# A change to a kernel

A Trainium2 kernel in raw Bass. Each change is traced through the code before it is run; then its result is given, and at the end why.

## The inputs

From the reference program:

~~~python
D_MODEL = 1024
BATCH = 1
SEQ = 512
DEPTH = 4
CHUNK = 64
QBLOCK = 128
ROPE_THETA = 10000.0
EPS = 1e-6
N_MIXERS = 3
N_A = (DEPTH + 2) // 3
N_B = (DEPTH + 1) // 3
N_C = DEPTH // 3
A_WIDTH = D_MODEL
CONV_WIDTH = 3
B_HEADS = 16
B_HEAD_DIM = 64
B_WIDTH = B_HEADS * B_HEAD_DIM
IDX_HEADS = 8
IDX_DIM = 64
IDX_ROPE_DIM = 32
TOPK_MAX = 256
B_IN_COLS = 4 * B_WIDTH + IDX_HEADS * IDX_DIM + IDX_DIM + IDX_HEADS
C_HEADS = 16
C_Q_LORA = 384
C_KV_LORA = 256
C_NOPE = 64
C_ROPE = 32
C_V = 64
C_QK = C_NOPE + C_ROPE
C_WIDTH = C_HEADS * C_V
C_IN_COLS = C_Q_LORA + C_KV_LORA + C_ROPE + C_WIDTH
DEPTH_2 = 1
CTX_LEN = 256
GRID_W = 64
NA_HEADS = 8
HEAD_DIM = 64
NA_WIDTH = NA_HEADS * HEAD_DIM
NA_WIN_ROWS = 8
NA_WIN_COLS = 16
GM_GROUPS = 8
GM_CHUNK = 128
GM_WIDTH = D_MODEL // 2
GM_GROUP_DIM = GM_WIDTH // GM_GROUPS
PEER_HEADS = 8
PEER_N_KEYS = 128
PEER_EXPERTS = PEER_N_KEYS * PEER_N_KEYS
PEER_TOPK = 16
PEER_QDIM = 256
PEER_HALF = PEER_QDIM // 2
PEER_BLOCK = 128
def setup_inputs(seed=0):
    out = dict(first_inputs(seed))
    for name, value in second_inputs(seed + 1).items():
        if name != "x":
            out[name + "_2"] = value
    return out
def setup_inputs(seed=0):
    import zlib
    import numpy as np
    out = dict(_drawn_inputs(seed))
    spreads = {}
    factors = {'a_conv_b': 2.838,
     'b_norm': 4.298,
     'b_q_norm': 8.0,
     'b_k_norm': 8.0,
     'c_norm': 8.0,
     'c_q_lat_norm': 8.0,
     'c_kv_lat_norm': 8.0,
     'c_q_norm': 8.0,
     'c_k_norm': 8.0,
     'ctx_2': 8.0,
     'c_ctx_2': 5.755,
     'ada_b_2': 4.896,
     'norm1_g_2': 28.963,
     'norm2_g_2': 200.0,
     'na_rpb_2': 200.0,
     'gm_ln_g_2': 200.0,
     'gm_bs_2': 64.0,
     'w_proj_a_2': 3.868,
     'final_g_2': 180.287,
     'peer_u_2': 2.773}
    for name, (base, spread) in spreads.items():
        noise = np.random.default_rng([zlib.crc32(name.encode()), seed]).standard_normal(out[name].shape)
        drawn = base * np.exp(spread * noise) if base else spread * noise
        out[name] = __import__('jax').numpy.asarray(drawn.astype(out[name].dtype))
    for name, factor in factors.items():
        out[name] = (out[name] * factor).astype(out[name].dtype)
    return out
~~~

## The kernel

This version passes the check below. Parts that the changes do not touch are left out, as marked.

~~~python
import concourse.bass as bass
from concourse import mybir
from contextlib import ExitStack
P = 128
D = 1024
S = 512
KT = D // P
NT = S // P
SLOT = 4096
NEG = -1.0e30
TAKEN = -3.0e38
EPS = 1e-6
# ... lines 13 to 16 left out
C_HEADS, C_NOPE, C_ROPE = 16, 64, 32
C_QK = C_NOPE + C_ROPE
C_Q_LORA, C_KV_LORA = 384, 256
# ... lines 20 to 32 left out
FIRST = {}
# ... lines 34 to 41 left out
CHUNK = {}
# ... lines 43 to 51 left out
FILL = {"b": 0, "c": 1, "a1": 9, "d1": 10, "d2": 11}
# ... lines 53 to 71 left out
ROUND = {}
# ... lines 73 to 77 left out
COLS = {}
# ... lines 79 to 84 left out
N_COLS = _n
CONST = {}
# ... lines 87 to 91 left out
N_CONST = _n
ROWS = {"b_qk": (0, 128), "c_qk": (128, 192), "gm_ln": (320, 512)}
N_ROWS = 832
def build(nc, wstream, cols_d, const_d, rows_d, pos_d, x_d, ctx_d, rpb_d, ws_d, out_d):
# ... lines 96 to 104 left out
    with ExitStack() as ctx:
        def sb(name, shape, dt=f32):
            return ctx.enter_context(nc.sbuf_tensor(name, shape, dt))
        def sem(name):
            return ctx.enter_context(nc.semaphore(name))
        ring = sb("ring", [P, 2, SLOT])
        xF = sb("xF", [P, KT, S])
        with ExitStack() as under:
            rest = under.enter_context(nc.sbuf_tensor("rest", [P, KT, S], f32r))
        hF = sb("hF", [P, KT, S])
        cols = sb("cols", [P, N_COLS])
        const = sb("const", [P, N_CONST])
        rows = sb("rows", [P, N_ROWS])
        posi = sb("posi", [P, NT], i32)
        posf = sb("posf", [P, NT])
        trig = sb("trig", [P, 4, NT, 32])
        rs = sb("rs", [P, 2, S])
# ... lines 122 to 139 left out
        d_rounded = rounded("d_rounded", 20480, KT, S)
# ... lines 141 to 151 left out
        work = sb("work", [P, WORK])
        bank = ctx.enter_context(nc.psum_tensor("bank", [P, 8, 512], f32))
        def area(at, *shape):
            n = 1
            for k in shape:
                n *= k
            assert at + n <= WORK, (at, n)
            flat = work[:, at:at + n]
            if len(shape) == 1:
                return flat
            names = "abcd"[:len(shape)]
            return flat.rearrange("p (" + " ".join(names) + ") -> p " + " ".join(names),
                                  **{k: v for k, v in zip(names, shape)})
        def col(name, k=0, n=1):
            return cols[:, COLS[name][0] + k:COLS[name][0] + k + n]
        def cst(name):
            return const[:, CONST[name][0]:CONST[name][0] + CONST[name][1]]
# ... lines 169 to 175 stand in the diff
        own = {e: sem(f"{e}_own_order") for e in ("act", "dve", "pool")}
        sems = {}
        def signal(name):
            if name not in sems:
                sems[name] = sem(name)
            return sems[name]
        class Order:
            def __init__(self, eng, name):
                self.eng, self.sem, self.n = eng, own[name], 0
            def __call__(self, ins):
                ins.then_inc(self.sem, 1)
                self.n = self.n + 1
                self.eng.wait_ge(self.sem, self.n)
# ... lines 189 to 204 left out
        def shaped(out, src):
            if len(out.shape) == 3:
                src = src.rearrange("p (h d) -> p h d", h=out.shape[1])
# ... lines 208 to 216 left out
        NORMS = ["a0", "b", "c", "a1", "d1", "d2", "final"]
        FUSED = NORMS[1:6]
        def first(i):
            return isinstance(i, int) and i == 0
# ... lines 221 to 232 left out
        squares = area(16384, KT, S)
# ... lines 234 to 279 left out
        b_att = Attention(B_FREE, 16384, 64, 2, 3,
                          lambda t, w: B_QK[:, t, w * P:(w + 1) * P],
                          lambda t, w: B_QK[:, t, 1024 + w * P:1024 + (w + 1) * P],
                          lambda t, h: B_V[:, t, h * 64:(h + 1) * 64],
                          B_Z, lambda qt, n: B_BIAS[:, qt, 0:n], 64 ** -0.5, "b")
        C_MASK = area(2048, S)
        C_ROW = area(2560, S)[0:2, :]
        FILL_ROW = area(24192, S)[0:2, :]
        c_att = Attention(C_FREE, 0, 96, 1, 2,
                          lambda t, w: C_QKT[:, t, w, :], lambda t, w: C_QKT[:, t, 16 + w, :],
                          lambda t, h: C_VT[:, t, h * 64:(h + 1) * 64],
                          C_Z, lambda qt, n: C_MASK[:, S - n:S], C_QK ** -0.5, "c")
        GV_TAKEN = 26
# ... lines 293 to 314 left out
        silu_c = small[:, 480:496]
# ... lines 316 to 355 left out
                    ends.append(("d_q_ready", r) if t < tiles - 1 else ("parts_used", c))
            return ends
# ... lines 358 to 368 stand in the diff
                sp.dma_start(ring[:, n % 2, 0:k], wstream[FIRST[name] + m][:, 0:k]).then_inc(slot_full[n % 2], 16)
                if (name, m) == ("a_out1", 0):
                    for v in range(3):
                        qc, kc = (0, 16, 48)[v], CONST["colmask"][0] + (0, 8, 32)[v]
                        for r in range(8):
                            sp.dma_start(D_MASK[16 * r:16 * r + 16, v, :], const_d[qc:qc + 16, kc:kc + 32])\
                                .then_inc(signal("n_mask_in"), 16)
                if (name, m) == ("d_ga", 0):
                    sp.wait_ge(signal("d_q_taken"), 18)
                    sp.dma_start(v_rows.rearrange("(t p) n -> p t n", p=P), D_VR).then_inc(signal("n_rows_out"), 16)
                if (name, m) == ("d_pb", 0):
                    sp.wait_ge(signal("n_rows_out"), 16)
                    sp.wait_ge(signal("parts_used"), CHUNK["d_pa"])
# ... lines 382 to 387 left out
            def reload(v):
                p = v % 2
                if v < 2:
                    sp.wait_ge(signal(f"spilled{p}"), U_SLOTS // 2 * 16)
                    for st in range(2):
                        sp.wait_ge(signal(f"g_stored{st}"), S // GT // 2 * 16)
                else:
                    sp.wait_ge(signal("w_lo_made"), 4 * (v - 2) + 4)
# ... lines 396 to 400 left out
            for s in range(2 * U_SLOTS):
                p, v = s % 2, s - U_SLOTS
                sp.wait_ge(slot_used[p], (peer + s) // 2)
                if v < 0:
                    sp.dma_start(ring[:, p, :], wstream[peer + 16 * (s // 8) + s % 8]).then_inc(slot_full[p], 16)
                else:
                    at = peer + 16 * (v // 8) + 8
                    sp.dma_start(ring[:, p, :].rearrange("p (k n) -> p k n", k=KT),
                                 wstream[at:at + KT].rearrange("k p n -> p k n")[:, :, v % 8 * 512:v % 8 * 512 + 512])\
                        .then_inc(slot_full[p], 16)
# ... lines 411 to 414 left out
            for p in range(2):
                sp.wait_ge(slot_full[p], (peer // 2 + U_SLOTS) * 16)
                sp.wait_ge(signal(f"hidden_in{p}"), U_SLOTS // 2 * 16)
                sp.wait_ge(signal(f"gates_in{p}"), U_SLOTS // 2 * 16)
            for k in range(0, KT, 2):
                sp.wait_ge(signal("out_ready"), k + 2)
                sp.dma_start(out_d[:, k:k + 2, :], hF[:, k:k + 2, :]).then_inc(stored, 16)
            sp.wait_ge(stored, KT // 2 * 16)
# ... lines 423 to 469 stand in the diff
                made, taken, c0 = signal("parts_made"), ROUND[name], CHUNK[name]
                tiles = 8 * (tag == "a1")
                def body(i):
                    for p in range(2):
                        if not first(i):
                            pe.wait_ge(done, tiles + 2 * i + p - 1)
                        for j in range(4):
                            out, w = bank[:, 4 * p + j, :], chunk_parts(c0 + j, KT, P)
                            pe.wait_ge(made, c0 + 8 * i + 4 * p + j + 1)
                            opening = first(i) and p == 0 and j == 0
                            for k in range(KT):
                                if opening:
# ... lines 482 to 484 left out
                            for k in range(KT):
                                if opening:
                                    pe.wait_ge(rest_, taken + k + 1)
# ... lines 488 to 493 stand in the diff
            def project_features(name, c0, n0, hi, lo, opening=None, free=(), between=None):
                made, used = signal("parts_made"), signal("parts_used")
                for m in range(2):
                    if m < len(free):
                        pe.wait_ge(signal(free[m][0]), free[m][1])
                    for j in range(4):
                        c = c0 + 4 * m + j
# ... lines 501 to 503 left out
                        for k in range(KT):
                            if fresh:
                                pe.wait_ge(signal("rounded"), ROUND[opening] + k + 1)
                            pe.matmul(out, w[0][:, k, :], hi[:, k, :], start=(k == 0), stop=False)
                            pe.matmul(out, w[1][:, k, :], hi[:, k, :], start=False, stop=False)
                        for k in range(KT):
                            if fresh:
                                pe.wait_ge(signal("rest_made"), ROUND[opening] + k + 1)
# ... lines 512 to 517 left out
            def token_chunk(c, p, ks, k_last, width, hi, lo, ready, opening=None):
                w = chunk_parts(c, len(ks), width)
                pe.wait_ge(signal("parts_made"), c + 1)
                for k in ks:
                    if opening is not None:
                        pe.wait_ge(signal("rounded"), ROUND[opening] + k + 1)
# ... lines 524 to 527 left out
                if opening is not None:
                    pe.wait_ge(signal("rest_made"), ROUND[opening] + ks[-1] + 1)
                for t in range(NT):
# ... lines 531 to 535 left out
                    elif ks[-1] == k_last:
                        mm.then_inc(ready, 1)
            def project_index():
                c = CHUNK["b_idx"]
                for m, (width, per) in enumerate(((512, 2), (72, 4))):
                    for k in range(0, KT, per):
# ... lines 542 to 547 stand in the diff
                    pe.wait_ge(by_act, 8 * i + 4 * p - 4)
                    for q in range(4):
                        token_chunk(c0 + 8 * (i - 1) + 4 * p + q, p, range(2 * q, 2 * q + 2), KT - 1, 512, b_rounded, rest, ready)
# ... lines 551 to 572 left out
            def attention(a, modulated=()):
# ... lines 574 to 593 left out
                def turn(n):
# ... lines 595 to 627 left out
            def latents():
                turned = signal("lat_turned")
                pe.wait_ge(signal("lat_scaled"), 1)
                for k in range(5):
                    c0 = k * P if k < 3 else C_Q_LORA + C_ROPE + (k - 3) * P
# ... lines 633 to 646 left out
            def latent_inputs():
# ... lines 648 to 650 left out
                c = CHUNK["c_lat"]
                for m, (width, per) in enumerate(((416, 2), (256, 4))):
                    for k in range(0, KT, per):
# ... lines 654 to 659 stand in the diff
                latents()
                gate_chunk(CHUNK["c_z0"] + 2, 2)
# ... lines 662 to 685 left out
            def norm_context():
                sq, done = signal("ctx_squared"), signal("ctx_summed")
                pe.wait_ge(signal("conv_convolved"), 16)
                for k in range(KT):
                    pe.wait_ge(sq, k + 1)
                    mm = pe.matmul(bank[:, 4, 0:CTX], ones, D_HC[:, k, :], start=(k == 0), stop=(k == KT - 1))
                mm.then_inc(done, 1)
            def feature_group(out, w, hi, lo, tiles, opening=None):
                for k in tiles:
                    if opening is not None:
                        pe.wait_ge(signal("rounded"), opening + k + 1)
                    pe.matmul(out, w[0][:, k - tiles[0], :], hi[:, k, :], start=(k == tiles[0]), stop=False)
                    pe.matmul(out, w[1][:, k - tiles[0], :], hi[:, k, :], start=False, stop=False)
                for k in tiles:
                    if opening is not None:
                        pe.wait_ge(signal("rest_made"), opening + k + 1)
                    mm = pe.matmul(out, w[0][:, k - tiles[0], :], lo[:, k, :], start=False, stop=(k == tiles[-1]))
                return mm
            def second_inputs():
                made, used, ready, taken = (signal(x) for x in ("parts_made", "parts_used", "d_q_ready", "d_q_taken"))
                c, g, tiles = CHUNK["d_q"], 0, range(KT)
                def features(m):
                    nonlocal c, g
                    for j in range(4):
# ... lines 710 to 713 left out
                        mm = feature_group(bank[:, g % 8, :], w, d_rounded, rest, tiles, ROUND["d1"] if g == 0 else None)
                        g += 1
                        if m == 1:
# ... lines 717 to 720 left out
                                pe.wait_ge(taken, g - 7)
                            mm = feature_group(bank[:, g % 8, 0:CTX], w, ctx_rounded, ctx_rest, tiles)
# ... lines 723 to 728 stand in the diff
                    for q in range(4):
                        pe.wait_ge(made, c + 1)
                        w = chunk_parts(c, 2, 512)
                        for k in (2 * q, 2 * q + 1):
                            for n, (hi, lo, t) in enumerate(rows_):
# ... lines 734 to 766 left out
            def key_queries():
                for g in range(16):
                    c = CHUNK["d_wq"] + g
                    pe.wait_ge(signal("parts_made"), c + 1)
                    if g >= 8:
# ... lines 772 to 777 stand in the diff
                pe.wait_ge(signal("d_q_taken"), 42)
                pe.wait_ge(signal("ctx_and_ws_in"), 32)
# ... lines 780 to 783 left out
                meet()
# ... lines 785 to 790 left out
            def neighbourhood():
# ... lines 792 to 805 left out
                def turn(n):
# ... lines 807 to 900 left out
            def outputs():
# ... lines 902 to 906 left out
                def slot(i, p):
                    pe.wait_ge(split, U_SLOTS + 2 * i + p + 1)
                    for r in range(ROWS_S):
                        pe.wait_ge(weighted, 8 * i + 4 * p + r + 1)
                        for k in range(KT):
                            opening = first(i) and p == 0 and r == 0
# ... lines 913 to 927 left out
            def key_scores():
# ... lines 929 to 931 left out
                for g in range(16):
# ... lines 933 to 939 left out
                    mm.then_inc(ready if g < 15 else slot_used[p], 1)
# ... lines 941 to 968 left out
            norm("d2")
# ... lines 970 to 973 left out
            norm("final")
        @block.scalar
# ... lines 976 to 997 stand in the diff
                    tables()
                if tag in ("d1", "d2"):
                    c, before = (0, 0) if tag == "d1" else (24, KT)
                    out = d_rounded if tag == "d1" else h2_rounded
                    for k in range(KT):
                        act.wait_ge(signal("norm_scaled"), before + k + 1)
                        act.activation(out[:, k, :], hF[:, k, :], ACT.Identity, bias=ada[:, 0, c + k:c + k + 1])\
                            .then_inc(signal("rounded"), 1)
                    if tag == "d2":
                        for k in range(KT):
# ... lines 1008 to 1015 stand in the diff
            def round_input(tag):
                stage, out = {"a0": ("a_in0", h_parts[:, 0]), "b": ("b", b_rounded), "c": ("c", b_rounded),
                              "a1": ("a_in1", h_parts[:, 0])}[tag]
                for k in range(KT):
                    round_tile(stage, k, out[:, k, :], hF[:, k, :], "normed", KT * NORMS.index(tag) + k + 1)
            def conv_in(name):
                ready, done = signal("parts_used"), signal("conv_convolved")
                gate_c, gate_z = signal("conv_gate_c"), signal("conv_gate_z")
                before, c0 = 8 * (name == "a_in1"), CHUNK[name]
                def round_y(m):
                    act.wait_ge(done, before + m + 1)
                    act.activation(rest[:, m, :], work_y[:, m, :], ACT.Copy).then_inc(signal("rounded"), 1)
                def body(i):
                    for p in range(2):
                        m = 2 * i + p
                        act.wait_ge(ready, c0 + 4 * m + 1)
                        if not first(i):
                            act.wait_ge(done, before + m - 1)
                        act.activation(conv_c[:, p, :], bank[:, 4 * p, :], ACT.Copy).then_inc(gate_c, 1)
                        act.wait_ge(ready, c0 + 4 * m + 3)
# ... lines 1036 to 1049 left out
            def take_alone(name, dst, widths, per, flip=0):
                ready, by_act = signal(name + "_ready"), signal(name + "_by_act")
                for m, width in enumerate(widths):
                    for t in range(NT):
                        if t < 3:
                            act.wait_ge(ready, 3 * m + t + 1)
                        else:
                            act.wait_ge(signal("parts_used"), CHUNK[name] + per * (m + 1))
                        act.activation(*shaped(dst(m, t), bank[:, 4 * ((half(name, m) + flip) % 2) + t, 0:width]),
                                       ACT.Copy).then_inc(by_act, 1)
            def take_gate(name, chunk, dst, groups):
                for g, b in groups:
                    act.wait_ge(signal("parts_used"), CHUNK[chunk] + (g if chunk == "b_in" else g % 4) + 1)
                    act.activation(dst[:, g, :], bank[:, b, :], ACT.Silu).then_inc(signal(name + "_by_act"), 1)
# ... lines 1064 to 1073 left out
            def square_heads(x, sq, before):
# ... lines 1075 to 1077 left out
                for t in range(NT):
                    if t >= len(sq):
                        act.wait_ge(reduced, NT * before + t - len(sq) + 1)
                    act.activation(sq[t % len(sq)], x(t), ACT.Square).then_inc(squared, 1)
# ... lines 1082 to 1098 left out
            def attention(a):
# ... lines 1100 to 1107 left out
                def exps(n):
                    u, qt, size = n // NT % 2, n % NT, (n % NT + 1) * P
                    act.wait_ge(shifted, n + 1)
                    act.activation(a.p[:, qt, 0:size], a.p[:, qt, 0:size], ACT.Exp, scale=a.row_scale(n),
                                   bias=a.nm[:, u, qt:qt + 1],
# ... lines 1113 to 1154 left out
            def norm_context():
                sq, done, root = signal("ctx_squared"), signal("ctx_summed"), signal("ctx_root")
# ... lines 1157 to 1196 left out
            def neighbourhood():
                weighed, turned, moved = signal("n_weighed"), signal("n_p_turned"), signal("n_p_moved")
                shifted, summed = signal("n_shifted"), signal("n_summed")
                def exps(n):
# ... lines 1201 to 1203 left out
                    act.activation(D_P[:, n % 3, :], D_P[:, n % 3, :], ACT.Exp, scale=0.125,
                                   bias=st[:, 2, qt:qt + 1], accum_out=st[:, 3, qt:qt + 1]).then_inc(weighed, 1)
# ... lines 1206 to 1321 left out
            act.activation(silu_c, col("c", 0, 16), ACT.Silu).then_inc(signal("silu_c"), 1)
# ... lines 1323 to 1374 left out
            norm("final")
        @block.vector
        def _(dve):
# ... lines 1378 to 1389 stand in the diff
                    order(v.tensor_scalar(turns, ang, float(1 / (2 * 3.141592653589793)), None, ALU.mult))
                    order(v.tensor_scalar(turns, turns, magic, None, ALU.add))
                    order(v.tensor_scalar(turns, turns, magic, None, ALU.subtract))
                    for part in two_pi:
                        order(v.tensor_scalar(tmp, turns, part, None, ALU.mult))
                        order(v.tensor_tensor(ang, ang, tmp, ALU.subtract))
                    order(v.tensor_scalar(ang, ang, 3.1415925, -3.1415925, ALU.min, ALU.max))
                    v.tensor_copy(trig[:, c0 + 1, :, 0:n], ang).then_inc(signal("angles"), 1)
                    order(v.tensor_scalar(tmp, ang, -1.0, None, ALU.mult))
                    order(v.tensor_tensor(tmp, tmp, ang, ALU.max))
                    v.tensor_scalar(trig[:, c0, :, 0:n], tmp, -1.0, 1.5707963267948966, ALU.mult, ALU.add)\
                        .then_inc(signal("angles"), 1)
            def take_rest(stage, k, out, x, hi):
# ... lines 1403 to 1421 stand in the diff
                                  hF[:, k - late, :], h_parts[:, 0, k - late, :])
                    if k >= late and tag == "d1":
                        rest_shifted("d1", k - late, rest, d_rounded, 0)
                    if k >= late and tag == "d2":
# ... lines 1426 to 1433 stand in the diff
                                       in1=hi[:, k, :], op0=ALU.add, op1=ALU.subtract).then_inc(signal("rest_made"), 1)
            def conv_in(name, j):
                gate_c, gate_z, done = (signal("conv" + x) for x in ("_gate_c", "_gate_z", "_convolved"))
                ready, c0, taken = signal("parts_used"), CHUNK[name], ROUND["a_out" + name[-1]]
# ... lines 1438 to 1444 left out
                def body(i):
                    for p in range(2):
# ... lines 1447 to 1449 left out
                        if not first(i):
                            dve.wait_ge(done, 8 * j + m - 1)
                        dve.wait_ge(gate_c, 8 * j + m + 1)
                        dve.wait_ge(ready, c0 + 4 * m + 2)
# ... lines 1454 to 1457 left out
                        order(v.scalar_tensor_tensor(out=y, in0=u[:, 0:512], scalar=tap[0], in1=y,
                                                     op0=ALU.mult, op1=ALU.add))
                        dve.wait_ge(ready, c0 + 4 * m + 4)
                        order(v.tensor_tensor(y, y, bank[:, 4 * p + 3, :], ALU.mult))
                        dve.wait_ge(gate_z, 8 * j + m + 1)
                        v.tensor_tensor(work_y[:, m, :], y, conv_z[:, p, :], ALU.mult).then_inc(done, 1)
                        if p or not first(i):
                            rest_y(m - 1)
# ... lines 1466 to 1478 stand in the diff
                    for j in range(4):
                        k = 4 * m + j
# ... lines 1481 to 1489 stand in the diff
                    for t in (2, 3):
                        if t == 2:
# ... lines 1492 to 1494 left out
                        v.tensor_copy(*shaped(dst(m, t), bank[:, 4 * ((half(name, m) + flip) % 2) + t, 0:width]))\
# ... lines 1496 to 1516 left out
            def head_sums(sq, before, at):
                squared, reduced = signal("heads_squared"), signal("heads_reduced")
                for t in range(NT):
                    dve.wait_ge(squared, NT * before + t + 1)
                    v.reduce_sum(small[:, at + 16 * t:at + 16 * t + 16],
                                 sq(t).rearrange("p (h d) -> p h d", h=16), AX).then_inc(reduced, 1)
# ... lines 1523 to 1567 left out
            def attention(a, modulated=()):
# ... lines 1569 to 1571 left out
                def bias(n):
# ... lines 1573 to 1582 left out
                def scale(n):
# ... lines 1584 to 1634 left out
            def take_row(m, b, row):
                n = AT["ada", m]
                dve.wait_ge(slot_used[n % 2], n // 2 + 1)
                v.tensor_copy(row, bank[0:2, b, :]).then_inc(signal("ada_row"), 1)
            def take_modulation(m, b):
                b0 = COLS["ada_b"][0]
                dve.wait_ge(signal("ada_turned"), m + 1)
                v.tensor_tensor(ada[:, :, ds(4 * m, 4)], bank[:, b, 0:8].rearrange("p (j s) -> p s j", s=2),
                                cols[:, ds(b0 + 4 * m, 4)].rearrange("p (a j) -> p a j", a=1)
                                .broadcast_to([P, 2, 4]), ALU.add).then_inc(signal("ada_taken"), 1)
# ... lines 1645 to 1682 left out
            def neighbourhood():
# ... lines 1684 to 1686 left out
                def scale(n):
# ... lines 1688 to 1698 left out
                def bias(n):
# ... lines 1700 to 1712 left out
                def rest_branch(k, turn):
                    dve.wait_ge(signal("rounded"), ROUND["d_pa"] + turn + 1)
                    v.tensor_tensor(rest[:, k, :], hF[:, k, :], branch_rounded[:, k, :], ALU.subtract)\
                        .then_inc(signal("rest_made"), 1)
                for k in range(4):
                    dve.wait_ge(signal("d_turned"), k + 1)
                    v.tensor_copy(hF[:, 4 + k, :], bank[:, 4 + k, :]).then_inc(signal("d_gated"), 1)
# ... lines 1720 to 1754 left out
            def add_gated():
                for g in range(8):
                    dve.wait_ge(signal("parts_used"), CHUNK["d_out"] + g + 1)
# ... lines 1758 to 1766 stand in the diff
                    for x, o, i in zip(values, out, places):
                        ins = v.max(o[:, sl], x)
# ... lines 1769 to 1849 left out
            def outputs():
# ... lines 1851 to 1867 left out
                    body(i)
                for k in range(KT):
# ... lines 1870 to 1877 stand in the diff
                    with_gains(turns_b(part, t), trig[:, 0, t, :], trig[:, 1, t, :], ROWS["b_qk"][0] + 64 * part, 32)
            conv_in("a_in0", 0)
# ... lines 1880 to 1943 left out
            norm("d2", lambda k: A2[:, k:k + 1], signal("norm_scaled"))
            meet()
            routing()
            gate_marks()
            outputs()
            norm("final", lambda k: col("final", k), ready=signal("out_ready"))
# ... lines 1950 to 1956 stand in the diff
                    for r in range(8):
                        for h in range(NA_HEADS):
# ... lines 1959 to 1992 left out
            def split_lo():
                hi, lo = signal("split_hi"), signal("split_lo")
                with pool.Fori(0, U_SLOTS) as i:
                    for p in range(2):
# ... lines 1997 to 2000 left out
                        pool.sem_inc(slot_used[p], 1)
            def weight_parts(name, slots, k_tiles, width, tokens=0, m0=0, c0=0, chunk=None, per=P):
                made, hi, used = signal("parts_made"), signal("parts_hi"), signal("parts_used")
                g, c = nc.gpsimd, CHUNK[chunk or name] + c0
                for m in range(m0, m0 + slots):
                    n = ring_at(name, m)
                    w = ring[:, n % 2, 0:k_tiles * width].rearrange("q (k n) -> q k n", k=k_tiles)
                    if tokens:
# ... lines 2009 to 2016 stand in the diff
                        g.tensor_copy(parts[0], source).then_inc(hi, 1)
                        pool.wait_ge(hi, c + 1)
                        g.tensor_tensor(parts[1], source, parts[0], ALU.subtract).then_inc(made, 1)
                        c += 1
                    pool.wait_ge(made, c)
                    pool.sem_inc(slot_used[n % 2], 1)
            weight_parts("a_in0", 8, KT, 512)
# ... lines 2024 to 2049 left out
            pool.wait_ge(signal("normed"), KT * 5)
# ... lines 2051 to 2061 left out
def _layout(inputs):
# ... lines 2063 to 2106 left out
    cols = {"b_norm": tiles(g["b_norm"][0]), "c_norm": tiles(g["c_norm"][0]),
# ... lines 2108 to 2115 left out
    cols = np.concatenate([cols[k] for k in COLS], 1)
    at = np.arange(P)
# ... lines 2118 to 2122 left out
    const = {"ident": np.eye(P), "ones": np.ones((P, P)),
             "diag": np.where((at[:, None] < 64) & (at[None] >= 64), NEG, 0.0),
             "inv32": np.tile(inv[0], (P, 1)), "inv16": np.tile(inv[1], (P, 1)),
             "iota": np.tile(at, (P, 1)), "colmask": np.concatenate([colmask, colmask]), "eps": np.full((P, 1), EPS)}
    const = np.concatenate([const[k] for k in CONST], 1).astype(np.float32)
    rows = np.concatenate([g["b_q_norm"][0], g["b_k_norm"][0], g["c_q_norm"][0], g["c_k_norm"][0],
                           g["gm_ln_g_2"][0]])
    rows = np.tile(rows, (P, 1))
# ... lines 2131 to 2154 left out
~~~

## The check

Each version is built for the chip and then run in the instruction-level simulator with its race detector on. The run must end, and the outputs must be finite and agree with the reference within bounds. A version can fail by a data race, a semaphore race, a deadlock, NaN or inf, wrong values, a read of memory that it has not written, or a refusal by the build. The simulator fills memory that was never written with NaN and refuses most reads of bytes that still belong to an earlier tile.

## Change 1, to the kernel above

~~~diff
--- before.py
+++ after.py
@@ -169,7 +169,6 @@
         ident, ones, diag, eps = cst("ident"), cst("ones"), cst("diag"), cst("eps")
         slot_full = [sem("slot_full0"), sem("slot_full1")]
         slot_used = [sem("slot_used0"), sem("slot_used1")]
-        loaded = sem("inputs_loaded")
         stage_over = sem("stage_over")
         stored = sem("out_stored")
         passed = sem("passed")
@@ -358,11 +357,19 @@
         block = ctx.enter_context(nc.Block())
         @block.sync
         def _(sp):
-            for dst, src in [(xF[:, :, :], x_d), (cols[:, :], cols_d), (const[:, :], const_d),
-                             (rows[:, :], rows_d), (posi[:, :], pos_d)]:
-                sp.dma_start(dst, src).then_inc(loaded, 16)
+            for dst, src in [(posi[:, :], pos_d), (const[:, :], const_d), (cols[:, :], cols_d)]:
+                sp.dma_start(dst, src).then_inc(signal("constants_in"), 16)
+            for p in range(2):
+                sp.dma_start(xF[:, 4 * p:4 * p + 4, :], x_d[:, 4 * p:4 * p + 4, :]).then_inc(signal(f"x_in{p}"), 16)
+            opening, first_w = ring[:, 0, :].rearrange("p (k n) -> p k n", k=KT), wstream[FIRST["a_in0"]]
+            first_w = first_w.rearrange("p (k n) -> p k n", k=KT)
+            sp.dma_start(opening[:, :, 0:P], first_w[:, :, 0:P]).then_inc(signal("opening_in"), 16)
+            sp.dma_start(opening[:, :, P:512], first_w[:, :, P:512]).then_inc(slot_full[0], 16)
+            sp.dma_start(rows[:, :], rows_d).then_inc(signal("rows_in"), 16)
             peer = FIRST["peer"]
             for n, (name, m) in enumerate(LOADS):
+                if n == 0:
+                    continue
                 if n >= 2:
                     sp.wait_ge(slot_used[n % 2], n // 2)
                 k = WORDS.get((name, m), SLOT)
@@ -423,47 +430,59 @@
         @block.tensor
         def _(pe):
             meet = Meeting(pe)
-            pe.wait_ge(loaded, 80)
+            pe.wait_ge(signal("constants_in"), 48)
             def slot_view(p, k, n):
                 return ring[:, p, 0:k * n].rearrange("q (k n) -> q k n", k=k)
             def begin_slot(p, turn):
                 pe.wait_ge(slot_full[p], turn * 16 + 16)
-            def modulation(m, b):
+            def modulation(m, b, ks=range(KT)):
                 n = AT["ada", m]
-                begin_slot(n % 2, n // 2)
-                pe.wait_ge(signal("silu_c"), 1)
-                if m:
-                    pe.wait_ge(signal("ada_taken"), m)
+                if ks[0] == 0:
+                    begin_slot(n % 2, n // 2)
+                    pe.wait_ge(signal("silu_c"), 1)
+                    if m:
+                        pe.wait_ge(signal("ada_taken"), m)
                 sc = silu_c.rearrange("p (k s) -> p k s", s=2)
                 w = slot_view(n % 2, KT, 512)
-                for k in range(KT):
+                for k in ks:
                     mm = pe.matmul(bank[0:2, b, :], sc[:, k, :], w[:, k, :], start=(k == 0), stop=(k == KT - 1))
-                mm.then_inc(slot_used[n % 2], 1)
+                if ks[-1] == KT - 1:
+                    mm.then_inc(slot_used[n % 2], 1)
             def turn_modulation(m, b, row):
                 pe.wait_ge(signal("ada_row"), m + 1)
                 for j in range(4):
                     mm = pe.transpose(bank[:, b, 2 * j:2 * j + 2], row[:, j * P:(j + 1) * P], ident[0:2, 0:2])
                 mm.then_inc(signal("ada_turned"), 1)
+            def turn_fill(tag, n):
+                if tag in FILL and n == 1:
+                    turn_modulation(FILL[tag], 5, FILL_ROW)
+                if tag in FILL and n == 3:
+                    pe.wait_ge(signal("ada_taken"), FILL[tag] + 1)
+            def token_sums(x, start):
+                for t in range(NT):
+                    mm = pe.matmul(bank[:, t, 0:2], x[:, t * P:(t + 1) * P], ones[:, 0:2], start=start, stop=not start)
+                return mm
             def norm(tag):
+                turn, x = NORMS.index(tag), hF if tag == "final" else squares
+                if tag in FUSED:
+                    pe.wait_ge(signal("residual_added"), KT * (turn - 1) + 6)
+                if tag == "final":
+                    pe.wait_ge(signal("v_added"), 6)
+                pe.wait_ge(signal("norm_added"), turn + 1)
+                token_sums(x[:, 0, :], True)
                 if tag in FILL:
-                    pe.wait_ge(signal("residual_added"), KT * (NORMS.index(tag) - 1) + 6)
-                    modulation(FILL[tag], 5)
-                sq, done, turn = signal("norm_squared"), signal("norm_summed"), NORMS.index(tag)
-                if tag in FUSED:
-                    pe.wait_ge(signal("norm_added"), turn)
-                    pe.matmul(bank[:, 0, :], ones, squares[:, 0, :], start=True, stop=True).then_inc(done, 1)
-                else:
-                    for k in range(KT):
-                        pe.wait_ge(sq, KT * turn + k + 1)
-                        mm = pe.matmul(bank[:, 0, :], ones, hF[:, k, :], start=(k == 0), stop=(k == KT - 1))
-                    mm.then_inc(done, 1)
+                    modulation(FILL[tag], 5, range(0, 1))
+                pe.wait_ge(signal("norm_squared"), KT * turn + KT)
+                token_sums(x[:, KT - 1, :], False).then_inc(signal("norm_summed"), 1)
                 if tag in FILL:
-                    turn_modulation(FILL[tag], 5, FILL_ROW)
-                    pe.wait_ge(signal("ada_taken"), FILL[tag] + 1)
-                if tag == "final":
-                    meet()
-            def await_input(tag, k):
-                pe.wait_ge(signal("normed"), KT * NORMS.index(tag) + k + 1)
+                    modulation(FILL[tag], 5, range(1, 2))
+                pe.wait_ge(signal("norm_inverted"), turn + 1)
+                for t in range(NT):
+                    mm = pe.matmul(bank[:, 4, t * P:(t + 1) * P], rs[:, 1, 2 * t:2 * t + 1].broadcast_to([P, P]), ident,
+                                   start=True, stop=True)
+                mm.then_inc(signal("norm_spread"), 1)
+                if tag in FILL:
+                    modulation(FILL[tag], 5, range(2, KT))
             def conv_in(name, tag):
                 used, done = signal("parts_used"), signal("conv_convolved")
                 rounded_, rest_ = signal("rounded"), signal("rest_made")
@@ -488,6 +507,8 @@
                                 mm = pe.matmul(out, w[0][:, k, :], h_parts[:, 1, k, :],
                                                start=False, stop=(k == KT - 1))
                             mm.then_inc(used, 1)
+                            if first(i) and p == 0:
+                                turn_fill(tag, j)
                 body(0)
                 with pe.Fori(1, 4) as i:
                     body(i)
@@ -542,6 +563,8 @@
                         token_chunk(c, (FIRST["b_idx"] + m) % 2, range(k, k + per), KT - 1, width, b_rounded, rest,
                                     signal("b_idx_ready"), "b" if m == 0 else None)
                         c += 1
+                        if m == 0:
+                            turn_fill("b", k // per)
             def project_b(i):
                 ready, by_act, c0 = signal("b_in_ready"), signal("b_in_by_act"), CHUNK["b_in"] + 8
                 for p in range(2):
@@ -654,6 +677,8 @@
                         token_chunk(c, m, range(k, k + per), KT - 1, width, b_rounded, rest, signal("c_lat_ready"),
                                     "c" if m == 0 else None)
                         c += 1
+                        if m == 0:
+                            turn_fill("c", k // per)
                 both("c_lat", 2)
                 gate_chunk(CHUNK["c_z0"], 0)
                 gate_chunk(CHUNK["c_z0"] + 1, 1)
@@ -723,6 +748,8 @@
                             g += 1
                         mm.then_inc(used, 1)
                         c += 1
+                        if m == 0:
+                            turn_fill("d1", j)
                 def tokens(rows_):
                     nonlocal c, g
                     pe.wait_ge(taken, g + len(rows_) - 8)
@@ -772,6 +799,7 @@
                         pe.wait_ge(signal("d_wq_taken"), g - 7)
                     feature_group(bank[:, g % 8, :], chunk_parts(c, KT, P), h2_rounded, h2_rest, range(KT),
                                   ROUND["d2"] if g == 0 else None).then_inc(signal("parts_used"), 1)
+                    turn_fill("d2", g)
                 meet()
             def spatial():
                 ready, mixed = signal("vn_ready"), signal("gm_mixed")
@@ -976,22 +1004,25 @@
         def _(act):
             meet = Meeting(act)
             order = Order(act, "act")
-            act.wait_ge(loaded, 80)
+            act.wait_ge(signal("constants_in"), 48)
             def tables():
                 act.wait_ge(signal("angles"), 4)
                 for j in range(4):
                     n = 32 if j < 2 else 16
                     act.activation(trig[:, j, :, 0:n], trig[:, j, :, 0:n], ACT.Sin).then_inc(signal("turned_angles"), 1)
             def norm(tag):
-                sq, done, root = signal("norm_squared"), signal("norm_summed"), signal("norm_root")
+                turn, x = NORMS.index(tag), hF if tag == "final" else squares
                 for k in range(KT):
+                    if tag == "a0":
+                        act.wait_ge(signal(f"x_in{k // 4}"), 16)
                     if tag in FUSED:
-                        act.wait_ge(signal("residual_added"), KT * (NORMS.index(tag) - 1) + k + 1)
+                        act.wait_ge(signal("residual_added"), KT * (turn - 1) + k + 1)
                     if tag == "final":
                         act.wait_ge(signal("v_added"), k + 1)
-                    act.activation((squares if tag in FUSED else hF)[:, k, :], xF[:, k, :], ACT.Square).then_inc(sq, 1)
-                act.wait_ge(done, NORMS.index(tag) + 1)
-                act.activation(rs[:, 0, :], bank[:, 0, :], ACT.Sqrt, scale=1.0 / D, bias=eps).then_inc(root, 1)
+                    act.activation(x[:, k, :], xF[:, k, :], ACT.Square).then_inc(signal("norm_squared"), 1)
+                act.wait_ge(signal("norm_summed"), turn + 1)
+                act.activation(rs[:, 0, 0:8].rearrange("p (t a) -> p t a", a=2), bank[:, 0:4, 0:2], ACT.Sqrt,
+                               scale=1.0 / D, bias=eps).then_inc(signal("norm_root"), 1)
                 if tag in ("a0", "b", "c", "a1"):
                     round_input(tag)
                 if tag == "a0":
@@ -1008,8 +1039,6 @@
                             act.wait_ge(signal("rest_made"), ROUND["d2"] + k + 1)
                             act.activation(hF[:, k, :], hF[:, k, :], ACT.Identity, bias=ada[:, 0, c + k:c + k + 1])\
                                 .then_inc(signal("normed"), 1)
-                if tag == "final":
-                    meet()
             def round_tile(stage, k, out, x, ready, count):
                 act.wait_ge(signal(ready), count)
                 act.activation(out, x, ACT.Copy).then_inc(signal("rounded"), 1)
@@ -1378,12 +1407,11 @@
             meet = Meeting(dve)
             order = Order(dve, "dve")
             v = nc.vector
-            dve.wait_ge(loaded, 80)
-            def tables():
-                order(v.tensor_copy(posf[:, :], posi[:, :]))
+            dve.wait_ge(signal("constants_in"), 48)
+            def tables(*kinds):
                 magic = 12582912.0
                 two_pi = (6.28125, 0.0019340515136718750, 1.2556659146019984e-06)
-                for n, at, c0 in ((32, "inv32", 0), (16, "inv16", 2)):
+                for n, at, c0 in kinds:
                     ang, turns, tmp = (area(2048 * j + 1024 * (n == 16), NT, n) for j in range(3))
                     for t in range(NT):
                         order(v.tensor_scalar(ang[:, t, :], cst(at), posf[:, t:t + 1], None, ALU.mult))
@@ -1403,19 +1431,18 @@
                 dve.wait_ge(signal("rounded"), ROUND[stage] + k + 1)
                 v.tensor_tensor(out, x, hi, ALU.subtract).then_inc(signal("rest_made"), 1)
             def norm(tag, gain, ready=None):
-                if tag in FILL:
-                    take_row(FILL[tag], 5, FILL_ROW)
-                    take_modulation(FILL[tag], 5)
+                turn = NORMS.index(tag)
                 if tag == "d2":
                     order(v.scalar_tensor_tensor(out=A2, in0=ada[:, 0, 32:40], scalar=1.0,
                                                  in1=col("norm2", 0, 8), op0=ALU.add, op1=ALU.mult))
-                dve.wait_ge(signal("norm_root"), NORMS.index(tag) + 1)
-                order(v.reciprocal(rs[:, 1, :], rs[:, 0, :]))
-                late = 2 if tag in ("b", "c", "d1", "d2") else KT
+                dve.wait_ge(signal("norm_root"), turn + 1)
+                v.reciprocal(rs[:, 1, 0:8], rs[:, 0, 0:8]).then_inc(signal("norm_inverted"), 1)
+                dve.wait_ge(signal("norm_spread"), turn + 1)
+                late = 5 if tag in ("b", "c", "d1", "d2") else KT
                 for k in range(KT + late):
                     if k < KT:
                         ins = v.scalar_tensor_tensor(out=hF[:, k, :], in0=xF[:, k, :], scalar=gain(k),
-                                                     in1=rs[:, 1, :], op0=ALU.mult, op1=ALU.mult)
+                                                     in1=bank[:, 4, :], op0=ALU.mult, op1=ALU.mult)
                         ins.then_inc(ready or signal("normed"), 1)
                     if k >= late and tag in ("a0", "a1"):
                         take_rest("a_in0" if tag == "a0" else "a_in1", k - late, h_parts[:, 1, k - late, :],
@@ -1426,8 +1453,9 @@
                         rest_shifted("d2", k - late, h2_rest, h2_rounded, 24)
                     if k >= late and tag in ("b", "c"):
                         take_rest(tag, k - late, rest[:, k - late, :], hF[:, k - late, :], b_rounded[:, k - late, :])
-                if tag == "final":
-                    meet()
+                if tag in FILL:
+                    take_row(FILL[tag], 5, FILL_ROW)
+                    take_modulation(FILL[tag], 5)
             def rest_shifted(stage, k, out, hi, shift):
                 dve.wait_ge(signal("rounded"), ROUND[stage] + k + 1)
                 v.scalar_tensor_tensor(out=out[:, k, :], in0=hF[:, k, :], scalar=ada[:, 0, shift + k:shift + k + 1],
@@ -1466,13 +1494,18 @@
                 order.laps(4, body, 10)
                 rest_y(7)
             def add_square(tag, k):
+                x = hF if tag == "final" else squares
                 dve.wait_ge(signal("norm_squared"), KT * NORMS.index(tag) + k + 1)
-                if k:
-                    ins = v.tensor_tensor(squares[:, 0, :], squares[:, 0, :], squares[:, k, :], ALU.add)
-                    if k < KT - 1:
-                        order(ins)
-                    else:
-                        ins.then_inc(signal("norm_added"), 1)
+                ins = v.tensor_tensor(x[:, 0, :], x[:, 0, :], x[:, k, :], ALU.add)
+                if k < KT - 2:
+                    order(ins)
+                else:
+                    ins.then_inc(signal("norm_added"), 1)
+            def squares_behind(tag, k):
+                if 2 <= k < KT - 1:
+                    add_square(tag, k - 1)
+                if k == KT - 2:
+                    add_square(tag, k)
             def add_residual(name, tag):
                 for m in range(2):
                     p = half(name, m)
@@ -1481,9 +1514,7 @@
                         dve.wait_ge(signal("parts_used"), CHUNK[name] + k + 1)
                         v.tensor_tensor(xF[:, k, :], xF[:, k, :], bank[:, 4 * p + j, :], ALU.add)\
                             .then_inc(signal("residual_added"), 1)
-                        if k:
-                            add_square(tag, k - 1)
-                add_square(tag, KT - 1)
+                        squares_behind(tag, k)
             def take_tokens(name, dst, widths, ends, flip=0):
                 ready, by_dve = signal(name + "_ready"), signal(name + "_by_dve")
                 for m, width in enumerate(widths):
@@ -1758,9 +1789,7 @@
                     v.scalar_tensor_tensor(out=xF[:, g, :], in0=bank[:, g, :], scalar=ada[:, 0, 16 + g:17 + g],
                                            in1=xF[:, g, :], op0=ALU.mult, op1=ALU.add)\
                         .then_inc(signal("residual_added"), 1)
-                    if g:
-                        add_square("d2", g - 1)
-                add_square("d2", KT - 1)
+                    squares_behind("d2", g)
             def top16(values, out, places):
                 for half in range(2):
                     sl = slice(8 * half, 8 * half + 8)
@@ -1870,8 +1899,14 @@
                     dve.wait_ge(signal("v_summed"), k + 1)
                     v.scalar_tensor_tensor(out=xF[:, k, :], in0=bank[:, k, :], scalar=ada[:, 0, 40 + k:41 + k],
                                            in1=xF[:, k, :], op0=ALU.mult, op1=ALU.add).then_inc(signal("v_added"), 1)
-            tables()
+                    squares_behind("final", k)
+            order(v.tensor_copy(posf[:, :], posi[:, :]))
+            tables((32, "inv32", 0))
+            for k in range(1, KT - 1):
+                add_square("a0", k)
             norm("a0", lambda k: col("a_norm0", k))
+            tables((16, "inv16", 2))
+            dve.wait_ge(signal("rows_in"), 16)
             dve.wait_ge(signal("turned_angles"), 4)
             for part in range(2):
                 for t in range(NT - part):
@@ -1950,7 +1985,7 @@
         @block.gpsimd
         def _(pool):
             order = Order(pool, "pool")
-            pool.wait_ge(loaded, 80)
+            pool.wait_ge(signal("constants_in"), 48)
             def arrange_bias():
                 for v in range(3):
                     qc, kc = (0, 16, 48)[v], (0, 8, 32)[v]
@@ -2009,8 +2044,11 @@
                         sources = [w[:, k:min(k + tokens, k_tiles), :] for k in range(0, k_tiles, tokens)]
                     else:
                         sources = [w[:, :, j:j + per] for j in range(0, width, per)]
-                    pool.wait_ge(slot_full[n % 2], n // 2 * 16 + 16)
-                    for source in sources:
+                    if n:
+                        pool.wait_ge(slot_full[n % 2], n // 2 * 16 + 16)
+                    for at, source in enumerate(sources):
+                        if n == 0 and at < 2:
+                            pool.wait_ge(signal("opening_in") if at == 0 else slot_full[0], 16)
                         if c >= 2:
                             pool.wait_ge(used, c - 1)
                         parts = chunk_parts(c, *source.shape[1:])
~~~

### Trace

1. Hunks in order.
- `loaded` goes. Constants come by `constants_in` (48), x by `x_in0`/`x_in1`, the first weight slot by `opening_in` and `slot_full[0]`, rows by `rows_in`.
- PE: `modulation` is split by `ks` (bank 5), and `turn_fill` moves the row transpose into the next projection. `token_sums` writes banks 0..3, columns 0:2, and a spread writes bank 4.
- PE calls: `turn_fill` in conv_in, b_idx, c_lat, second_inputs features and key_queries.
- ACT: squares go to `squares` or `hF`, Sqrt reads `bank[:, 0:4, 0:2]`, and the final `meet` is gone.
- DVE: `tables` is split, there is a small reciprocal, `in1` comes from bank 4, `late` is 5, and `take_row`/`take_modulation` move to the end of norm. `add_square` now stops at tile 6.
- Pool: source 0 waits `opening_in`, source 1 waits `slot_full[0]`.

2. Input loads. Three DMAs share `constants_in` and the wait is 48, the full total, so all have landed. The Trainium skill (DMA: Bandwidth & Descriptors) says only the full count means landed data, and that is the count used. ACT waits `x_in{k // 4}` at 16: k=0..3 reads half 0 and k=4..7 half 1. DVE reads xF only after `norm_root`, which follows all eight squares. `with_gains` on rows is behind `rows_in`.

3. First slot. `opening` is 8 x 512 = 4096 elements. Pool's sources have columns 0:128, 128:256, 256:384, 384:512. Source 0 waits `opening_in` 16 and source 1 waits `slot_full[0]` 16. For n=2 the wait is 2//2*16+16 = 32, so the total still fits. The SP loop skips n=0 and n=2 waits `slot_used[0]` 1. Nothing is counted twice.

4. Norm arithmetic. DVE adds k=1..6 into tile 0. `k < KT - 2` sends k=1..5 through `order`, and k=6 increments `norm_added`. For a0 the explicit `range(1, 7)` does this. For the others, `squares_behind` gives k=2→1, 3→2, 4→3, 5→4, 6→5 and 6. So the count is turn+1 in every norm, final included. Tile 7 is read by PE after `norm_squared` KT*turn+8. The two matmuls per bank, start then not start, sit in banks 0..3, while the modulation group between them is in bank 5. The skill's PSUM page makes `first_mm` clear one bank only, so the groups do not disturb each other.

5. Spread: lhsT is the [P,1] inverse broadcast to [P,P] and rhs is `ident`, so output row m, column n is the inverse of token n. Both are SBUF operands. DVE then takes one PSUM tensor, bank 4, which is legal. PE waits `norm_inverted` and DVE waits `norm_spread`, so the chain ACT, DVE, PE, DVE has no cycle.

6. Does `token_sums` write bank 3 while DVE still takes residual k=7? `norm_added` is now signalled before k=7 is taken. In `add_gated` and `outputs` k=7 is bank 7, which is harmless. In `add_residual` the bank is `4 * half(name, m) + j`; if m=1 had half 0 this would collide in bank 3. The definition of `half` is left out, so this is not used as a finding. The constant 6, which the passing code used to guard bank 5, fits p=m.

7. Bank 4 is read by DVE until `normed` 8. In conv_in, d1 and d2 the first chunk is in bank 0 and waits for `rounded` up to k=7, hence `normed` 8. c_lat uses p=0 for its first slot. b_idx uses `(FIRST["b_idx"] + m) % 2`, and that parity is left out.

8. Deadlock through `turn_fill`? After chunk 1 PE waits `ada_row`. DVE reaches `take_row` after its norm loop, which needs only `rounded` from ACT, and `slot_used` was incremented by `modulation(..., range(2, KT))` before the projection. `take_modulation` then needs `ada_turned`, which PE issues. At chunk 3 PE waits `ada_taken`. The chain runs forward for all five tags. Bank 5 is next written by chunk 5 of conv_in or by the second slot, after that wait.

9. Which bytes does the moved `take_row` write? `FILL_ROW = area(24192, S)[0:2, :]`: work elements 24192..24703 on partitions 0 and 1. What is alive there at the end of norm rather than at its start? `d_rounded = rounded("d_rounded", 20480, KT, S)` is at 20480 and has 4096 elements, so 20480..24575. The body of `rounded` is left out, but 20480 directly follows `squares = area(16384, KT, S)` in the same numbering. Tile 7 starts at 20480+3584 = 24064, so FILL_ROW covers tile 7, columns 128..511, on two partitions.

10. Follow tag d1. The old order was `take_row`, `take_modulation`, reciprocal, normed, and only then ACT's `act.activation(out[:, k, :], hF[:, k, :], ...)` into `d_rounded`; the row was dead by then. In the new order DVE runs k=0..12, with `rest_shifted("d1", 7)` at k=12. That waits `rounded` for tile 7, so `d_rounded[:, 7]` is already written. Next comes `take_row(10, 5, FILL_ROW)`, whose only wait is `slot_used[n % 2]`, met by PE's modulation before the projection.

11. PE at that time: group g=0 reads `hi[:, 7, :]` after `rounded`, and its lo matmuls wait for `rest_made` 8. Then j=1 runs `feature_group(..., d_rounded, rest, ...)` over all eight tiles, and only afterwards does `turn_fill("d1", 1)` wait for `ada_row`. PE's reads of `d_rounded[:, 7]` in groups 0 and 1 therefore have no order with DVE's copy. The later groups are ordered by `ada_row`, but read the modulation row in place of tile 7 on partitions 0 and 1. The first effect is a race, the second, on a chip, wrong values.

12. Remaining places. The `tables` half moved behind norm a0 writes work 1024.., 3072.. and 5120..; whether `h_parts` lies there is left out. Final norm uses hF for squares, and DVE overwrites it with the normed tiles only after `norm_root`, so after PE's last read. The removed final `meet` had no work behind it.

13. Weighing. Loads, counts and the PSUM chain hold on the printed lines. The moved row copy lands in `d_rounded` tile 7 while PE reads it, with no wait between them on any schedule, provided 20480 counts in work elements. The unseen bank parity and the late tables would, if faulty, be races too. Forecast: the race detector stops the run in the d1 projection, before the wrong values can be compared.

Verdict before the run: it fails with a data race (chance of passing: 20 in 100).

### Result

The version failed with a data race.

~~~text
RaceCondition: Single-core race (core 0)
WRITE(work) without proper synchronization with prior op READ(d_rounded) which is DVE instruction #1409, but this WRITE is only synchronized with DVE instructions through #1403.
Prior Instruction I-15605 : DVE TensorScalarPtr wait:S[rounded]>=85 out=[dt.float32r@rest_set+3584:[[4096, 128], [1, 512]]] in=[dt.float32@hF_set+3584:[[4096, 128], [1, 512]], dt.float32@ada_set+7:[[96, 128], [1, 1]], dt.float32r@d_rounded_set+3584:[[4096, 128], [1, 512]]] op0=AluOpType.add reverse0=False op1=AluOpType.subtract reverse1=False apply_transpose=False is_tensor_scalar_addr=False is_scalar_tensor_tensor=True is_tensor_tensor_scan=False negate_second_output=False  update:S[rest_made]++1
Current Instruction I-15607 : DVE TensorCopy wait:S[slot_used0]>=29 out=[dt.float32@work_set+24192:[[32900, 2], [1, 512]]] in=[dt.float32@bank_set+2560:[[4096, 2], [1, 512]]]  update:S[ada_row]++1
~~~

## Why change 1 failed

Another version passed the same check. Against the failing version:

~~~diff
--- before.py
+++ after.py
@@ -283,7 +283,7 @@
                           B_Z, lambda qt, n: B_BIAS[:, qt, 0:n], 64 ** -0.5, "b")
         C_MASK = area(2048, S)
         C_ROW = area(2560, S)[0:2, :]
-        FILL_ROW = area(24192, S)[0:2, :]
+        FILL_ROW = rs[0:2, 1, :]
         c_att = Attention(C_FREE, 0, 96, 1, 2,
                           lambda t, w: C_QKT[:, t, w, :], lambda t, w: C_QKT[:, t, 16 + w, :],
                           lambda t, h: C_VT[:, t, h * 64:(h + 1) * 64],
@@ -478,7 +478,7 @@
                     modulation(FILL[tag], 5, range(1, 2))
                 pe.wait_ge(signal("norm_inverted"), turn + 1)
                 for t in range(NT):
-                    mm = pe.matmul(bank[:, 4, t * P:(t + 1) * P], rs[:, 1, 2 * t:2 * t + 1].broadcast_to([P, P]), ident,
+                    mm = pe.matmul(bank[:, 4, t * P:(t + 1) * P], rs[:, 0, 8 + 2 * t:9 + 2 * t].broadcast_to([P, P]), ident,
                                    start=True, stop=True)
                 mm.then_inc(signal("norm_spread"), 1)
                 if tag in FILL:
@@ -1436,7 +1436,7 @@
                     order(v.scalar_tensor_tensor(out=A2, in0=ada[:, 0, 32:40], scalar=1.0,
                                                  in1=col("norm2", 0, 8), op0=ALU.add, op1=ALU.mult))
                 dve.wait_ge(signal("norm_root"), turn + 1)
-                v.reciprocal(rs[:, 1, 0:8], rs[:, 0, 0:8]).then_inc(signal("norm_inverted"), 1)
+                v.reciprocal(rs[:, 0, 8:16], rs[:, 0, 0:8]).then_inc(signal("norm_inverted"), 1)
                 dve.wait_ge(signal("norm_spread"), turn + 1)
                 late = 5 if tag in ("b", "c", "d1", "d2") else KT
                 for k in range(KT + late):
~~~

`FILL_ROW = area(24192, S)[0:2, :]` lies over live data. `d_rounded` starts at work element 20480, so its tile 7 is 24064..24575 and the row covers its columns 128..511 on partitions 0 and 1. The change moved `take_row` from the head of `norm` to its tail. In d1, `late` is 5, so k=12 runs `rest_shifted` on tile 7, which is read #1409 (`rounded`>=85). The copy follows with only `slot_used0`>=29.

Counting back from #1409 over the 16 instructions of the loop, #1403 is the multiply of tile 7. It is reached through `norm_scaled` and `rounded`; PE waits for `rest_made`, but DVE waits for nothing that follows from it before the copy. The message shows it for this pair: even on one engine, here VectorE, this write over bytes just read needs a synchronised predecessor.

At the head of `norm`, the copy preceded ACT's write of `d_rounded`, which protected it.

The repair puts the row in `rs[0:2, 1, :]` and moves the inverses to `rs[:, 0, 8:16]`, which frees that half. It is a cure.

A chip would be harmed. By the code, groups after `turn_fill("d1", 1)` read the modulation row as `d_rounded` tile 7, and groups 0 and 1 may do so (not run). For the reported DVE pair alone, the skill pages measure only read-after-write.

The trace in hindsight. Steps 9 to 11 decided it: the overlap, columns 128..511, k=12 and the lone `slot_used` wait all recount correctly. Step 13 is false in "in the d1 projection": the reported pair is inside `norm("d1")`, DVE's read #1409 against DVE's copy. Step 10 had both instructions in view but did not name them as a pair; the PE pair that step 11 chose is real by the code, though unreported. Steps 7 and 10 name `normed` for d1 and d2, where ACT's rounding waits for `norm_scaled`; the order they draw holds with that signal. Steps 6, 7, 9 and 12 leaned on left-out lines; the message confirms step 9's overlap. The passing version keeps the lines behind the doubts on bank 3, the `b_idx` parity and the late `tables`, so the simulator's checks clear them there. The passing version also keeps the `turn_fill` chain, so step 8's closing holds in simulation.

To carry over. When a scratch write moves from the head of a stage to its tail, convert its area to element ranges and list every view filled in between, including reads by the same engine just before it. Check that its wait covers those readers.
